# A change to a kernel

A Trainium2 kernel in Tile for eight cores. Each change is traced through the code before it is run; then its result is given, and at the end why.

## The inputs

From the reference program:

~~~python
D_MODEL = 2048
BATCH = 1
SEQ = 256
DEPTH = 2
CHUNK = 64
N_GROUPS = 4
W_G = D_MODEL // N_GROUPS
D_MIX = N_GROUPS * W_G
GMLP_BLOCK = 128
GMLP_HEADS = 4
GMLP_HEAD_DIM = W_G // GMLP_HEADS
MLA_NOPE = 128
MLA_ROPE = 64
MLA_V = 128
MLA_HEADS = W_G // MLA_V
Q_LORA = 3 * D_MODEL // 16
KV_LORA = D_MODEL // 8
ROPE_THETA = 10000.0
Q_BLOCK = 128
SCONV_K = 3
CONF_K = 31
D_FF = 11 * D_MODEL // 4
FFN_K = 3
LN_EPS = 1e-5
RMS_EPS = 1e-6
ALPHA = (2.0 * DEPTH) ** 0.25
BETA = (8.0 * DEPTH) ** -0.25
IN_WIDTHS = (2 * W_G, Q_LORA, KV_LORA, MLA_ROPE, W_G, W_G, W_G, 2 * W_G)
IN_COLS = sum(IN_WIDTHS)
IN_SPLITS = tuple(sum(IN_WIDTHS[:i + 1]) for i in range(len(IN_WIDTHS) - 1))
kernel_name = "hybrid_headgroup_streaming_encoder"
~~~

The reference program's inputs, by name, type and shape, before any split over the cores:

~~~text
x: bfloat16 [1, 256, 2048]
c: bfloat16 [1, 2048]
w_mod: bfloat16 [2, 2048, 12288]
b_mod: bfloat16 [2, 12288]
w_in: bfloat16 [2, 2048, 4288]
gmlp_ln_g: bfloat16 [2, 512]
gmlp_ln_b: bfloat16 [2, 512]
gmlp_w_s: bfloat16 [2, 4, 128, 128]
gmlp_b_s: bfloat16 [2, 4, 128]
mla_q_norm: bfloat16 [2, 384]
mla_w_uq: bfloat16 [2, 384, 768]
mla_kv_norm: bfloat16 [2, 256]
mla_w_ukv: bfloat16 [2, 256, 1024]
sconv_w: bfloat16 [2, 3, 512]
conf_w_dw: bfloat16 [2, 31, 512]
conf_b_dw: bfloat16 [2, 512]
conf_ln_g: bfloat16 [2, 512]
conf_ln_b: bfloat16 [2, 512]
w_out: bfloat16 [2, 2048, 2048]
post_mix_g: bfloat16 [2, 2048]
post_mix_b: bfloat16 [2, 2048]
ffn_w_up: bfloat16 [2, 2048, 11264]
ffn_w_conv: bfloat16 [2, 3, 5632]
ffn_b_conv: bfloat16 [2, 5632]
ffn_w_down: bfloat16 [2, 5632, 2048]
post_ffn_g: bfloat16 [2, 2048]
post_ffn_b: bfloat16 [2, 2048]
~~~

## The kernel

This version passes the check below. Parts that the changes do not touch are left out, as marked.

~~~python
import math
import numpy as np
import concourse.bass as bass
from concourse import mybir
BF = mybir.dt.bfloat16
FH = mybir.dt.float16
F32 = mybir.dt.float32
ALU = mybir.AluOpType
ACT = mybir.ActivationFunctionType
AX = mybir.AxisListType
ALL = ("core_a", "core_b", "hbm")
HEAD = ("core_a", "core_b")
GROUPS = [list(range(8))]
D = 2048
T = 128
NH = 2
DEPTH = 2
ALPHA = (2.0 * DEPTH) ** 0.25
GC = 0.7978845608028654
NEG = -1e30
def input_shard_spec():
    last8 = (None, ALL)
# ... lines 23 to 43 left out
def _tables():
# ... lines 45 to 50 left out
    cs = np.concatenate([cos, cos, -sin, sin], 0)
    rope = np.concatenate([c4, s4, cs], 1).astype(np.float32)
    perm = np.zeros((128, 8, 128), np.float32)
    for m in range(64):
        for dst, src in ((m, m), (64 + m, (m + 32) % 64)):
            perm[96 + src % 8, src // 8, dst] = 1.0
    ident = np.eye(128, dtype=np.float32)
    mask = np.zeros((128, 256), np.float32)
# ... lines 59 to 62 left out
    sel[64:96, 1] = 1.0 / 256
    sel[0:64, 2] = 1.0 / 512
    sel[0, 3] = 0.0
    sel[:, 4] = 1.0
    f32 = np.concatenate([rope, ident], 1)
    b16 = np.concatenate([ident, perm.reshape(128, 1024), mask, sel], 1)
    return f32, b16
class K:
    pass
def kernel(tc, ins, outs):
    nc = tc.nc
    out = outs[0]
    f32np, b16np = _tables()
    tabf_d = nc.inline_tensor(f32np, name="tabf")
    tabb_d = nc.inline_tensor(b16np, name="tabb")
    pid = nc.sync.partition_id()
    V, S, P, PE = nc.vector, nc.scalar, nc.gpsimd, nc.tensor
    import contextlib
    with contextlib.ExitStack() as es:
        cp = es.enter_context(tc.sbuf_pool(name="cp", bufs=1))
        wp = es.enter_context(tc.sbuf_pool(name="wp", bufs=1))
        ap_ = es.enter_context(tc.sbuf_pool(name="ap", bufs=2))
        psb = es.enter_context(tc.psum_pool(name="psb", bufs=4))
        pss = es.enter_context(tc.psum_pool(name="pss", bufs=4))
        def ct(shape, dt, name):
            return cp.tile(shape, dt, name=name)
        def at(shape, dt, tag, bufs=1):
            return ap_.tile(shape, dt, name=tag, tag=tag, bufs=bufs)
        def big(shape=(128, 512), dt=F32):
            return psb.tile(list(shape), dt, name="big", tag="big")
        def small(shape, dt=F32):
            return pss.tile(list(shape), dt, name="small", tag="small")
        S.preload_act_table_set("natural_log_exp_and_others")
        def collect(dst, src, pat, stream, kind="repeat"):
            with tc.collective(
                replica_groups=GROUPS, shared_outs=[dst], sems=1, stream=stream
            ) as cc:
                (rs,) = cc.sems
                inc = cc.remote_dma_broadcast_einops(dst, src, remote_sem=rs, **{kind: pat})
                cc.wait_inc(rs, inc, acquire=[dst])
        wloads = []
        def wdma(o, i):
            ins_ = nc.sync.dma_start(out=o, in_=i)
            if len(wloads) >= 3:
                tc.add_manual_dep(
                    ins_.ins,
                    wloads[-3].ins.name,
                    mybir.DependencyInfo(mybir.DependencyClass.Sync, mybir.DependencyReason.DATA),
                    reason="window",
                )
            wloads.append(ins_)
            return ins_
        cT = ct([128, 16], BF, "cT")
        nc.sync.dma_start(out=cT[:], in_=ins["c"][0].rearrange("(p k) -> p k", k=16))
        xin = ct([128, 2, 256], BF, "xin")
        nc.sync.dma_start(out=xin[:], in_=ins["x"][0].rearrange("(h p) d -> p h d", p=128))
        modw = {}
        def load_mod(l, m):
            v = ins["w_mod"][l].rearrange("(p k) c -> p k c", k=16)
            modw[l, m] = []
            for q in range(2):
                w = wp.tile([128, 8, 256], BF, name="wmod", tag="wmod", bufs=3)
                wdma(w[:], v[:, 8 * q : 8 * q + 8, bass.ds(pid * 256 + m * 2048, 256)])
                modw[l, m].append(w)
        tabb = ct([128, 128 + 1024 + 256 + 8], BF, "tabb")
        P.dma_start(out=tabb[:], in_=tabb_d[:, :])
        tabf = ct([128, 896], F32, "tabf")
        S.dma_start(out=tabf[:], in_=tabf_d[:, :])
        C4, S4, CS = tabf[:, 0:256], tabf[:, 256:512], tabf[:, 512:768]
        identf = tabf[:, 768:896]
        identb = tabb[:, 0:128]
        perm = tabb[:, 128:1152].rearrange("p (r m) -> p r m", r=8)
        mkq, mkk = tabb[:, 1152:1280], tabb[:, 1280:1408]
        selb = tabb[:, 1408:1416]
        load_mod(0, 0)
        load_mod(0, 1)
        vr = ct([20, 256], BF, "vr")
        spid = S.partition_id()
        for l in range(2):
            S.dma_start(
                out=vr[6 * l : 6 * l + 6, :],
                in_=ins["b_mod"][l].rearrange("(m c) -> m c", m=6)[:, bass.ds(spid * 256, 256)],
            )
        for i, nm in enumerate(["post_mix_g", "post_mix_b", "post_ffn_g", "post_ffn_b"]):
            S.dma_start(out=vr[12 + 2 * i : 14 + 2 * i, :], in_=ins[nm][:, :])
        cr = ct([72, 128], BF, "cr")
        V.memset(cr[:], 0.0)
        for l in range(2):
            S.dma_start(out=cr[31 * l : 31 * l + 31, 0:64], in_=ins["conf_w_dw"][l])
            S.dma_start(out=cr[31 * l + 28 : 31 * l + 31, 64:128], in_=ins["sconv_w"][l])
        for i, nm in enumerate(["gmlp_ln_g", "conf_b_dw", "conf_ln_g", "conf_ln_b"]):
            S.dma_start(out=cr[62 + 2 * i : 64 + 2 * i, 0:64], in_=ins[nm][:, :])
        fr = ct([8, 704], BF, "fr")
        for l in range(2):
            S.dma_start(out=fr[3 * l : 3 * l + 3, :], in_=ins["ffn_w_conv"][l])
        S.dma_start(out=fr[6:8, :], in_=ins["ffn_b_conv"][:, :])
        ws_in = ct([128, 2, 128], BF, "ws_in")
        for l in range(2):
            S.dma_start(out=ws_in[:, l, :], in_=ins["gmlp_w_s"][l, 0])
        bsr = ct([128, 2, 128], BF, "bsr")
        V.memset(bsr[:], 0.0)
        S.dma_start(out=bsr[0:1, :, :], in_=ins["gmlp_b_s"][:, 0, :].unsqueeze(0))
        gb_b = ct([128, 2, 64], BF, "gb_b")
        S.dma_start(out=gb_b[:], in_=ins["gmlp_ln_b"][:, :].unsqueeze(0).broadcast_to([128, 2, 64]))
        gn = ct([128, 2, 8], BF, "gn")
        V.memset(gn[:], 0.0)
        for l in range(2):
            S.dma_start(out=gn[0:48, l, :], in_=ins["mla_q_norm"][l].rearrange("(r p) -> p r", p=48))
            S.dma_start(out=gn[64:96, l, :], in_=ins["mla_kv_norm"][l].rearrange("(r p) -> p r", p=32))
        w_in_t, w_o_t, w_q_t, w_k_t = [], [], [], []
        def load_win(l):
            w = wp.tile([128, 16, 552], BF, name="win", tag="win", bufs=1)
            V.memset(w[:, :, 496:512], 0.0)
            v = ins["w_in"][l].rearrange("(k p) c -> p k c", p=128)
            segs = [
                (448, 1024, 48, 48), (512, 1408, 32, 32), (544, 1664, 8, 8),
                (0, 0, 64, 64), (64, 1728, 64, 64), (128, 3776, 64, 64), (192, 2240, 64, 64),
                (256, 3264, 64, 64), (320, 2752, 64, 64), (384, 512, 64, 64),
            ]
            for dst, base, mul, n in segs:
                wdma(w[:, :, dst : dst + n], v[:, :, bass.ds(pid * mul + base, n)])
            w_in_t.append(w)
        def load_mla(l):
            wq = wp.tile([128, 8, 384], FH, name="wq", tag="wq", bufs=1)
            wk = wp.tile([128, 8, 192], FH, name="wk", tag="wk", bufs=1)
            wr = wp.tile([128, 8, 192], BF, name="wr", tag="wr", bufs=1)
            V.memset(wq[:], 0.0)
            V.memset(wk[:], 0.0)
            v = ins["mla_w_uq"][l].rearrange("(r p) c -> p r c", p=48)
            wdma(wr[0:48], v)
            kv = ins["mla_w_ukv"][l].rearrange("(r p) c -> p r c", p=32)
            h = pid // 2
            wdma(wr[64:96, :, 0:128], kv[:, :, bass.ds(h * 256, 128)])
            wdma(wr[64:96, :, 128:192], kv[:, :, bass.ds(h * 128 + pid * 64 + 128, 64)])
            g = gn[0:48, l, :].unsqueeze(2).broadcast_to([48, 8, 192])
            V.tensor_tensor(wq[0:48, :, 0:192], wr[0:48], g, ALU.mult)
            gk = gn[64:96, l, :].unsqueeze(2).broadcast_to([32, 8, 192])
            V.tensor_tensor(wk[64:96, :, :], wr[64:96, :, :], gk, ALU.mult)
            V.tensor_copy(wq[0:48, :, 192:256], wq[0:48, :, 128:192])
            for o in (256, 320):
                V.tensor_copy(wq[0:48, :, o : o + 32], wq[0:48, :, 160:192])
                V.tensor_copy(wq[0:48, :, o + 32 : o + 64], wq[0:48, :, 128:160])
            w_q_t.append(wq)
            w_k_t.append(wk)
        def load_wout(l):
            w = wp.tile([128, 8, 2, 256], BF, name="wo", tag="wo", bufs=1)
            for j, half, grp in ((0, 0, 0), (0, 1, 2), (1, 0, 3), (1, 1, 1)):
                wdma(
                    w[64 * half : 64 * half + 64, :, j, :],
                    ins["w_out"][l, 512 * grp : 512 * grp + 512, :].rearrange("(r p) c -> p r c", p=64),
                )
            w_o_t.append(w)
        def load_up(l):
            v = ins["ffn_w_up"][l].rearrange("(k p) c -> p k c", p=128)
            ch = []
            for q in range(4):
                w = wp.tile([128, 4, 2, 704], BF, name="wup", tag="wup", bufs=4)
                for g in range(2):
                    wdma(w[:, :, g, :], v[:, 4 * q : 4 * q + 4, bass.ds(pid * 704 + g * 5632, 704)])
                ch.append(w)
            return ch
        def combine_up(ch):
            w = wp.tile([128, 16, 2, 64], BF, name="wcomb", tag="wcomb", bufs=1)
            for q in range(4):
                V.tensor_copy(w[:, 4 * q : 4 * q + 4, :, :], ch[q][:, :, :, 640:704])
            return w
        wd_last = ct([128, 2048], BF, "wdl")
        P.memset(wd_last[64:128, :], 0.0)
        def load_down(l):
            v = ins["ffn_w_down"][l]
            ch = []
            for q in range(5):
                w = wp.tile([128, 2048], BF, name="wdn", tag="wdn", bufs=5)
                wdma(w[:], v[128 * q : 128 * q + 128, :])
                ch.append(w)
            wdma(wd_last[0:64, :], v[640:704, :])
            ch.append(wd_last)
            return ch
        def transpose(dst_ps, src, kpart):
            PE.transpose(dst_ps, src, identb[0:kpart, 0:kpart])
        identh = ct([128, 128], FH, "identh")
        V.tensor_copy(identh[:], identb)
        eps_ln = ct([128, 1], F32, "eps_ln")
        V.memset(eps_ln[:], 1e-5)
        eps_rms = ct([128, 1], F32, "eps_rms")
        V.memset(eps_rms[:], 1e-6)
        ones_b = ct([128, 128], BF, "ones_b")
        V.memset(ones_b[:], 1.0)
        vcol = ct([128, 2, 20], F32, "vcol")
        pv = small([128, 2, 32], BF)
        for j in range(2):
            transpose(pv[:, j, 0:20], vr[:, 128 * j : 128 * j + 128], 20)
        V.tensor_copy(vcol[:], pv[:, :, 0:20])
        ccol = ct([128, 72], F32, "ccol")
        pc = small([128, 72], BF)
        transpose(pc[:], cr[0:72, :], 72)
        V.tensor_copy(ccol[:], pc[:])
        ccolb = ct([128, 64], BF, "ccolb")
        V.tensor_copy(ccolb[:], pc[:, 0:64])
        fcol = ct([128, 6, 8], F32, "fcol")
        V.memset(fcol[:], 0.0)
        pf = small([128, 6, 8], BF)
        for i in range(6):
            n = 128 if i < 5 else 64
            transpose(pf[0:n, i, :], fr[:, 128 * i : 128 * i + n], 8)
        V.tensor_copy(fcol[:, 0:5, :], pf[:, 0:5, :])
        V.tensor_copy(fcol[0:64, 5, :], pf[0:64, 5, :])
        ce = ct([128, 16], F32, "ce")
        S.activation(ce[:], cT[:], ACT.Exp, scale=-1.0)
        V.tensor_scalar(ce[:], ce[:], 1.0, None, ALU.add)
        V.reciprocal(ce[:], ce[:])
        V.tensor_tensor(ce[:], cT[:], ce[:], ALU.mult)
        cact = ct([128, 16, 2], BF, "cact")
        V.tensor_copy(cact[:, :, 0], ce[:])
        V.tensor_tensor(cact[:, :, 1], ce[:], cact[:, :, 0], ALU.subtract)
        wsT = ct([128, 2, 128], BF, "wsT")
        pw = small([128, 2, 128], BF)
        for l in range(2):
            transpose(pw[:, l, :], ws_in[:, l, :], 128)
        V.tensor_copy(wsT[:], pw[:])
        V.memset(wsT[64:128, :, 0:64], 0.0)
# ... lines 284 to 287 left out
        for l in range(2):
            pt = small([64, 128])
            PE.matmul(pt[:], gb_b[:, l, :], wsT[:, l, :], start=True, stop=False)
            PE.matmul(pt[:], one0[:], bsr[:, l, :], start=False, stop=True)
            V.tensor_copy(trow[0:64, l, :], pt[:])
        cd = []
        def build_taps(l):
            t_ = wp.tile([128, 31, 128], BF, name="cd", tag="cd", bufs=1)
            V.tensor_tensor(
                t_[:],
                identb.unsqueeze(1).broadcast_to([128, 31, 128]),
                ccolb[:, 31 * l : 31 * l + 31].unsqueeze(2).broadcast_to([128, 31, 128]),
                ALU.mult,
            )
            cd.append(t_)
        build_taps(0)
        wst = {}
        for n, (l, nm) in enumerate([(0, "mix"), (0, "ffn"), (1, "mix"), (1, "ffn")]):
            g = vcol[:, :, 12 + l if nm == "mix" else 16 + l]
            b = vcol[:, :, 14 + l if nm == "mix" else 18 + l]
            t_ = ct([128, 2, 8], BF, f"wst{n}")
            inv = 1.0 / D
            V.memset(t_[:, :, 0:1], inv)
            V.tensor_scalar(t_[:, :, 1], g, inv, None, ALU.mult)
            V.scalar_tensor_tensor(t_[:, :, 2], g, inv, g, ALU.mult, ALU.mult)
            V.scalar_tensor_tensor(t_[:, :, 3], g, inv, b, ALU.mult, ALU.mult)
            V.tensor_scalar(t_[:, :, 4], b, inv, None, ALU.mult)
            V.scalar_tensor_tensor(t_[:, :, 5], b, inv, b, ALU.mult, ALU.mult)
            wst[l, nm] = t_
        xh = [ct([128, 30 + 256], FH, f"xh{l}") for l in range(2)]
        gbuf = [ct([128, 6, 2 + 256], FH, "gb")] * 2
        kT = [ct([128, 256], FH, f"kT{l}") for l in range(2)]
        krT = [ct([128, 256], FH, f"krT{l}") for l in range(2)]
        vT = [ct([128, 2, 128], FH, f"vT{l}") for l in range(2)]
        for l in range(2):
            P.memset(xh[l][:, 0:30], 0.0)
            P.memset(vT[l][:, :, 0:64], 0.0)
        P.memset(gbuf[0][:, :, 0:2], 0.0)
        vn = [ct([128, 128], FH, f"vn{h}") for h in range(2)]
        hid = [ct([128, 6, T], BF, f"hid{h}") for h in range(2)]
        for h in range(2):
# ... lines 329 to 331 left out
        def mod_part(l, ms):
            pm = small([128, len(ms), 2, 2])
            for a, m in enumerate(ms):
                w = modw[l, m]
                for j in range(2):
                    for k in range(16):
                        PE.matmul(
                            pm[:, a, j, :], w[k // 8][:, k % 8, 128 * j : 128 * j + 128], cact[:, k, :],
                            start=(k == 0), stop=(k == 15),
                        )
            for a, m in enumerate(ms):
                t_ = ct([128, 2], F32, f"mod{l}_{m}")
                bias = vcol[:, :, 6 * l + m]
                V.scalar_tensor_tensor(t_[:], pm[:, a, :, 0], 1.0 if m in (1, 2, 4, 5) else 0.0, bias, ALU.add, ALU.add)
                V.tensor_tensor(t_[:], t_[:], pm[:, a, :, 1], ALU.add)
                mod[l, m] = t_
        def rstd(dst, negvar, eps):
            n = dst.shape[1]
            lnv = at([128, n], F32, "lnv", 4)
            S.activation(lnv[:], negvar, ACT.Ln, scale=-1.0, bias=eps)
            S.activation(dst, lnv[:], ACT.Exp, scale=-0.5)
        def bcast_rows(ps, cols):
            for i, c in enumerate(cols):
                PE.matmul(ps[:, i, :], c.broadcast_to([128, 128]), identf, start=True, stop=True)
        hall = [ct([128, 16, T], FH, f"hall{h}") for h in range(2)]
        yall = [ct([128, 16, T], FH, f"yall{h}") for h in range(2)]
        rsum = [yall[h][:].rearrange("p (r j) t -> p r (j t)", j=2) for h in range(2)]
# ... lines 359 to 362 left out
        def norm(h, z, post, pre):
# ... lines 364 to 416 left out
            if post:
# ... lines 418 to 424 left out
                for j in range(2):
                    V.tensor_scalar(x1[:, j, :], n[:, j, :], post[0][:, j : j + 1], post[1][:, j : j + 1], ALU.mult, ALU.add)
            if not pre:
                return x1
            pb2 = small([128, 2, 128])
            bcast_rows(pb2, list(pre_c))
            bc = lambda p, i: p[:, i : i + 1, :].broadcast_to([128, 2, T])
            m = at([128, 2, T], F32, "m")
            V.tensor_tensor(m[:], x1[:], bc(pb2, 0), ALU.mult)
            V.tensor_tensor(m[:], m[:], bc(pb2, 1), ALU.add)
            hm = at([128, 2, T], FH, f"hm{h}")
            for j in range(2):
                V.tensor_scalar(hm[:, j, :], m[:, j, :], pre[0][:, j : j + 1], pre[1][:, j : j + 1], ALU.mult, ALU.add)
            collect(hall[h][:].rearrange("p (r j) t -> p r (j t)", j=2), hm[:].rearrange("p j t -> p (j t)"), "R p f -> S p R f", f"h{h}")
            a = at([128, 2, T], F32, f"ax{h}")
            S.mul(a[:], x1[:], ALPHA)
            ax[h] = a
            return x1
        def sigm(dst, e):
            V.tensor_scalar(dst, e, 1.0, None, ALU.add)
            V.reciprocal(dst, dst)
        def gelu(src, n, tag, h):
            a = at([128, n], F32, f"ga{tag}{h}")
            b = at([128, n], F32, f"gb{tag}{h}")
            p = src.shape[0]
            A, B = a[0:p, :], b[0:p, :]
            S.activation(A, src, ACT.Square)
            V.tensor_scalar(A, A, 2 * GC * 0.044715, 2 * GC, ALU.mult, ALU.add)
            V.tensor_tensor(A, A, src, ALU.mult)
            S.activation(A, A, ACT.Exp, scale=-1.0)
            sigm(A, A)
            V.tensor_tensor(B, src, A, ALU.mult)
            return B
        def mixers(l, h):
            t0 = T * h
            H, W = hall[h], w_in_t[l]
            def proj(dst, lo, n):
                for k in range(16):
                    PE.matmul(dst, W[:, k, lo : lo + n], H[:, k, :], start=(k == 0), stop=(k == 15))
            pl = big([104, T])
            proj(pl[:], 448, 104)
            lm = at([128, T], FH, f"lm{h}")
            S.copy(lm[0:104, :], pl[:])
            collect(lall[h][0:104], lm[0:104, :], "R p f -> S p R f", f"l{h}")
            m2 = big([128, T])
            proj(m2[:], 128, 128)
            m3 = big([128, T])
            proj(m3[:], 256, 128)
            pvv = small([128, 64])
            for k in range(16):
                PE.matmul(pvv[:], H[:, k, :], W[:, k, 384:448], start=(k == 0), stop=(k == 15))
            m1 = big([128, T])
            proj(m1[:], 0, 128)
            sg = at([128, T], F32, "sg")
            S.activation(sg[0:64, :], m2[0:64, :], ACT.Exp, scale=-1.0)
            S.copy(sg[64:128, :], m2[64:128, :])
            sigm(sg[0:64, :], sg[0:64, :])
            V.tensor_tensor(xh[l][:, 30 + t0 : 30 + t0 + T], sg[:], m3[:], ALU.mult)
            gv = gelu(pvv[:], 64, "v", h)
            cs = at([128, 4], F32, f"cs{h}")
            jk = at([128, 64], F32, "jk")
            S.activation(jk[:], gv, ACT.Copy, scale=1.0 / 512, accum_out=cs[:, 0:1])
            S.activation(jk[:], gv, ACT.Square, scale=512.0**-0.5, accum_out=cs[:, 1:2])
            pcv = small([128, T])
            for k in range(31):
                PE.matmul(pcv[:], cd[l][:, k, :], xh[l][:, t0 + k : t0 + k + T], start=(k == 0), stop=(k == 30))
            Y = at([128, 2, T], FH, f"Y{h}")
            sb = at([128, T], F32, "sb")
            S.copy(sb[64:128, :], m1[64:128, :])
            yd = at([128, T], FH, f"yd{h}")
            S.activation(yd[:], pcv[:], ACT.Identity, bias=ccol[:, 64 + l : 65 + l])
            yq = at([128, T], BF, "yq")
            S.activation(yq[:], yd[:], ACT.Square)
# ... lines 498 to 504 left out
            LA = lall[h]
# ... lines 506 to 519 left out
            wq, wk = w_q_t[l], w_k_t[l]
            def lat(dst, w, lo, n=128):
                for R in range(8):
                    PE.matmul(dst, w[0:104, R, lo : lo + n], LA[0:104, R, :], start=(R == 0), stop=(R == 7))
# ... lines 524 to 572 left out
            V.tensor_tensor(nv[:, 0:2], s2[:, :, 0], s2[:, :, 0], ALU.mult)
            V.tensor_tensor(nv[:, 2:4], nv[:, 0:2], s2[:, :, 1], ALU.subtract)
            rstd(nv[:, 4:6], nv[:, 2:4], eps_ln[:])
            V.scalar_tensor_tensor(nv[:, 6:8], s2[:, :, 0], -1.0, nv[:, 4:6], ALU.mult, ALU.mult)
            V.tensor_scalar(vn[h][:, 0:64], gv, nv[:, 4:5], nv[:, 6:7], ALU.mult, ALU.add)
            pcb = small([128, 2, 128])
            bcast_rows(pcb, [nv[:, 5:6], nv[:, 7:8]])
            pmx = small([128, T])
            PE.matmul(pmx[:], vn[h][:], wsT[:, l, :], start=True, stop=True)
            ya = at([128, T], F32, "ya")
            V.scalar_tensor_tensor(ya[0:64, :], pmx[0:64, :], ccol[0:64, 62 + l : 63 + l], trow[0:64, l, :], ALU.mult, ALU.add)
            V.tensor_tensor(Y[0:64, 0, :], ya[0:64, :], gu, ALU.mult)
            yn = at([128, T], F32, "yn")
            N = yn[0:64, :]
            V.tensor_tensor(N, yd[0:64, :], pcb[0:64, 0, :], ALU.mult)
            V.tensor_tensor(N, N, pcb[0:64, 1, :], ALU.add)
            V.tensor_scalar(N, N, ccol[0:64, 66 + l : 67 + l], ccol[0:64, 68 + l : 69 + l], ALU.mult, ALU.add)
            ye = at([128, T], F32, "ye")
            S.activation(ye[0:64, :], N, ACT.Exp, scale=-1.0)
            sigm(ye[0:64, :], ye[0:64, :])
            V.tensor_tensor(Y[0:64, 1, :], N, ye[0:64, :], ALU.mult)
            collect(yall[h][:].rearrange("p (r j) t -> p r (j t)", j=2), Y[:].rearrange("p j t -> p (j t)"), "R p f -> S p R f", f"h{h}")
        def resid(h, ps, gate):
            z = at([128, 2, T], F32, f"z{h}")
            for j in range(2):
                V.scalar_tensor_tensor(z[:, j, :], ps[:, j, :], gate[:, j : j + 1], ax[h][:, j, :], ALU.mult, ALU.add)
            return z
        def out_proj(l, h):
            W = w_o_t[l]
            ps = big([128, 2, T])
            for j in range(2):
                for k in range(16):
                    PE.matmul(ps[:, j, :], W[:, k // 2, k % 2, 128 * j : 128 * j + 128], yall[h][:, k, :], start=(k == 0), stop=(k == 15))
            return resid(h, ps, mod[l, 2])
        def ffn_up(l, h, W, WC):
            H = hall[h]
            t0 = T * h
            for i in (5, 0, 1, 2, 3, 4):
                if i == 5:
                    pg = big([128, T])
                    for k in range(16):
                        PE.matmul(pg[:], WC[:, k, :, :].rearrange("p g c -> p (g c)"), H[:, k, :], start=(k == 0), stop=(k == 15))
                    n = 64
                    gp, vp = pg[0:64, :], pg[64:128, :]
                else:
                    n = 128
                    pg = big([128, T])
                    for k in range(16):
                        PE.matmul(pg[:], W[k // 4][:, k % 4, 0, 128 * i : 128 * i + 128], H[:, k, :], start=(k == 0), stop=(k == 15))
                    pv_ = big([128, T])
                    for k in range(16):
                        PE.matmul(pv_[:], W[k // 4][:, k % 4, 1, 128 * i : 128 * i + 128], H[:, k, :], start=(k == 0), stop=(k == 15))
                    gp, vp = pg[:], pv_[:]
                G = gbuf[l]
                fc = lambda c: fcol[0:n, i, c : c + 1]
                S.copy(G[0:n, i, 2 + t0 : 2 + t0 + T], gp)
                a = at([128, T], F32, "fa", 2)[0:n, :]
                S.activation(a, gp, ACT.Identity, scale=fc(3 * l + 2), bias=fc(6 + l))
                V.scalar_tensor_tensor(a, G[0:n, i, 1 + t0 : 1 + t0 + T], fc(3 * l + 1), a, ALU.mult, ALU.add)
                V.scalar_tensor_tensor(a, G[0:n, i, t0 : t0 + T], fc(3 * l), a, ALU.mult, ALU.add)
                e = at([128, T], F32, "fe", 2)[0:n, :]
                S.activation(e, a, ACT.Exp, scale=-1.0)
                sigm(e, e)
                V.tensor_tensor(a, a, vp, ALU.mult)
                V.tensor_tensor(hid[h][0:n, i, :], a, e, ALU.mult)
        def ffn_down(l, h, W):
            dm = at([128, 8, 2, T], FH, "dm")
            for b in range(4):
                ps = big([128, 4, T])
                for m in range(4):
                    c0 = 128 * (4 * b + m)
                    for n_, i in enumerate((5, 0, 1, 2, 3, 4)):
                        PE.matmul(ps[:, m, :], W[i][:, c0 : c0 + 128], hid[h][:, i, :], start=(n_ == 0), stop=(n_ == 5))
                dst = dm[:, 2 * b : 2 * b + 2, :, :].rearrange("p s j t -> p (s j) t")
                if b % 2:
                    S.copy(dst, ps[:])
                else:
                    V.tensor_copy(dst, ps[:])
            collect(rsum[h], dm[:].rearrange("p s j t -> p s (j t)"), "R p S f -> S p R f", f"h{h}", "rearrange")
            pz = big([128, 2, T])
            for R in range(8):
                PE.matmul(pz[:].rearrange("p j t -> p (j t)"), identh[:], rsum[h][:, R, :], start=(R == 0), stop=(R == 7))
            return resid(h, pz, mod[l, 5])
        def final(h, x1):
            xb = at([128, 2, T], BF, f"xb{h}")
            V.tensor_copy(xb[:], x1[:])
            po = small([128, 2, 128], BF)
            for j in range(2):
                transpose(po[:, j, :], xb[:, j, :], 128)
            fm = at([128, 256], BF, f"fm{h}")
            V.tensor_copy(fm[:], po[:].rearrange("p j d -> p (j d)"))
            fo = yall[h][:].rearrange("p (r j) t -> p r (j t)", j=2).bitcast(BF)
            collect(fo, fm[:], "R p f -> S p R f", f"h{h}")
            nc.sync.dma_start(out=out[0, T * h : T * h + T, :], in_=yall[h][:].rearrange("p k t -> p (k t)").bitcast(BF))
        load_win(0)
        load_mla(0)
        load_mod(0, 2)
        load_wout(0)
        load_mod(0, 3)
        load_mod(0, 4)
        wup = load_up(0)
        load_mod(0, 5)
        wdn = load_down(0)
        z0 = []
        for h in range(2):
            px = small([128, 2, T], BF)
            for j in range(2):
                transpose(px[:, j, :], xin[:, h, 128 * j : 128 * j + 128], 128)
            z = at([128, 2, T], F32, f"z{h}")
            V.tensor_copy(z[:], px[:])
            z0.append(z)
        mod_part(0, (0, 1))
        for h in range(2):
            norm(h, z0[h], None, (mod[0, 1], mod[0, 0]))
        for l in range(2):
            nxt = None
            for h in range(2):
                mixers(l, h)
            mod_part(l, (2,))
            mod_part(l, (3, 4))
            pg, pb = vcol[:, :, 12 + l], vcol[:, :, 14 + l]
            for h in range(2):
                z = out_proj(l, h)
                norm(h, z, (pg, pb, wst[l, "mix"]), (mod[l, 4], mod[l, 3]))
            mod_part(l, (5,))
            if l == 0:
                load_mod(1, 0)
                load_mod(1, 1)
                load_win(1)
                load_mla(1)
                build_taps(1)
            wcomb = combine_up(wup)
            for h in range(2):
                ffn_up(l, h, wup, wcomb)
            if l == 0:
                mod_part(1, (0, 1))
                load_mod(1, 2)
                load_wout(1)
                load_mod(1, 3)
                load_mod(1, 4)
                nup = load_up(1)
            pg, pb = vcol[:, :, 16 + l], vcol[:, :, 18 + l]
            for h in range(2):
                z = ffn_down(l, h, wdn)
                if l == 0:
                    norm(h, z, (pg, pb, wst[l, "ffn"]), (mod[1, 1], mod[1, 0]))
                else:
                    x1 = norm(h, z, (pg, pb, wst[l, "ffn"]), None)
                    final(h, x1)
            if l == 0:
                load_mod(1, 5)
                wdn = load_down(1)
                wup = nup
~~~

## The check

Each version is built for the chip and then run in the instruction-level simulator with its race detector on. The run must end, and the outputs must be finite and agree with the reference within bounds. A version can fail by a data race, a semaphore race, a deadlock, NaN or inf, wrong values, a read of memory that it has not written, or a refusal by the build. The simulator fills memory that was never written with NaN and refuses most reads of bytes that still belong to an earlier tile. Tile gives a tile its slot at its first write; tiles of one tag take their slots in the order in which the code first writes them, while other ready work may be reordered; a deadlock over slots is found when the kernel is built. The race detector takes semaphore waits and drains, with what follows from them, as order. Queue order serves between TensorE's matmuls and transposes, except in the row-tile case below; on another engine it does not order a compute instruction's write after an earlier compute instruction's read, whatever the distance. It also counts as data races, when nothing orders them, two engines on one PSUM bank and 32-partition quadrant, reads included; two matmuls from different row tiles of one tiling mode into one bank and quadrant; and two Pool instructions in which different Q7 cores both read or both write the same 16 partitions, the cores being counted from each operand's start partition. A wait on an engine's compute instruction covers its earlier compute instructions. Most reads of SBUF or PSUM bytes last written under another tensor's name are refused, padding included.

## Change 1, to the kernel above

~~~diff
--- before.py
+++ after.py
@@ -119,15 +119,15 @@
         modw = {}
         def load_mod(l, m):
             v = ins["w_mod"][l].rearrange("(p k) c -> p k c", k=16)
-            modw[l, m] = []
+            w = wp.tile([128, 16, 256], BF, name="wup", tag="wup", bufs=5)
             for q in range(2):
-                w = wp.tile([128, 8, 256], BF, name="wmod", tag="wmod", bufs=3)
-                wdma(w[:], v[:, 8 * q : 8 * q + 8, bass.ds(pid * 256 + m * 2048, 256)])
-                modw[l, m].append(w)
+                wdma(w[:, 8 * q : 8 * q + 8, :], v[:, 8 * q : 8 * q + 8, bass.ds(pid * 256 + m * 2048, 256)])
+            modw[l, m] = w
         tabb = ct([128, 128 + 1024 + 256 + 8], BF, "tabb")
-        P.dma_start(out=tabb[:], in_=tabb_d[:, :])
+        S.dma_start(out=tabb[:, 0:128], in_=tabb_d[:, 0:128])
         tabf = ct([128, 896], F32, "tabf")
-        S.dma_start(out=tabf[:], in_=tabf_d[:, :])
+        S.dma_start(out=tabf[:, 768:896], in_=tabf_d[:, 768:896])
+        P.dma_start(out=tabb[:, 128:1416], in_=tabb_d[:, 128:1416])
         C4, S4, CS = tabf[:, 0:256], tabf[:, 256:512], tabf[:, 512:768]
         identf = tabf[:, 768:896]
         identb = tabb[:, 0:128]
@@ -146,33 +146,44 @@
         for i, nm in enumerate(["post_mix_g", "post_mix_b", "post_ffn_g", "post_ffn_b"]):
             S.dma_start(out=vr[12 + 2 * i : 14 + 2 * i, :], in_=ins[nm][:, :])
         cr = ct([72, 128], BF, "cr")
-        V.memset(cr[:], 0.0)
-        for l in range(2):
-            S.dma_start(out=cr[31 * l : 31 * l + 31, 0:64], in_=ins["conf_w_dw"][l])
-            S.dma_start(out=cr[31 * l + 28 : 31 * l + 31, 64:128], in_=ins["sconv_w"][l])
+        P.memset(cr[:], 0.0)
+        for l in range(2):
+            P.dma_start(out=cr[31 * l : 31 * l + 31, 0:64], in_=ins["conf_w_dw"][l])
+            P.dma_start(out=cr[31 * l + 28 : 31 * l + 31, 64:128], in_=ins["sconv_w"][l])
         for i, nm in enumerate(["gmlp_ln_g", "conf_b_dw", "conf_ln_g", "conf_ln_b"]):
-            S.dma_start(out=cr[62 + 2 * i : 64 + 2 * i, 0:64], in_=ins[nm][:, :])
+            P.dma_start(out=cr[62 + 2 * i : 64 + 2 * i, 0:64], in_=ins[nm][:, :])
         fr = ct([8, 704], BF, "fr")
         for l in range(2):
-            S.dma_start(out=fr[3 * l : 3 * l + 3, :], in_=ins["ffn_w_conv"][l])
-        S.dma_start(out=fr[6:8, :], in_=ins["ffn_b_conv"][:, :])
+            P.dma_start(out=fr[3 * l : 3 * l + 3, :], in_=ins["ffn_w_conv"][l])
+        P.dma_start(out=fr[6:8, :], in_=ins["ffn_b_conv"][:, :])
         ws_in = ct([128, 2, 128], BF, "ws_in")
         for l in range(2):
-            S.dma_start(out=ws_in[:, l, :], in_=ins["gmlp_w_s"][l, 0])
+            P.dma_start(out=ws_in[:, l, :], in_=ins["gmlp_w_s"][l, 0])
         bsr = ct([128, 2, 128], BF, "bsr")
-        V.memset(bsr[:], 0.0)
-        S.dma_start(out=bsr[0:1, :, :], in_=ins["gmlp_b_s"][:, 0, :].unsqueeze(0))
+        P.memset(bsr[:], 0.0)
+        P.dma_start(out=bsr[0:1, :, :], in_=ins["gmlp_b_s"][:, 0, :].unsqueeze(0))
         gb_b = ct([128, 2, 64], BF, "gb_b")
-        S.dma_start(out=gb_b[:], in_=ins["gmlp_ln_b"][:, :].unsqueeze(0).broadcast_to([128, 2, 64]))
+        P.dma_start(out=gb_b[:], in_=ins["gmlp_ln_b"][:, :].unsqueeze(0).broadcast_to([128, 2, 64]))
         gn = ct([128, 2, 8], BF, "gn")
-        V.memset(gn[:], 0.0)
-        for l in range(2):
-            S.dma_start(out=gn[0:48, l, :], in_=ins["mla_q_norm"][l].rearrange("(r p) -> p r", p=48))
-            S.dma_start(out=gn[64:96, l, :], in_=ins["mla_kv_norm"][l].rearrange("(r p) -> p r", p=32))
+        P.memset(gn[:], 0.0)
+        for l in range(2):
+            P.dma_start(out=gn[0:48, l, :], in_=ins["mla_q_norm"][l].rearrange("(r p) -> p r", p=48))
+            P.dma_start(out=gn[64:96, l, :], in_=ins["mla_kv_norm"][l].rearrange("(r p) -> p r", p=32))
+        gnf = ct([128, 2, 8], F32, "gnf")
+        P.tensor_copy(gnf[:], gn[:])
+        P.dma_start(out=tabf[:, 0:768], in_=tabf_d[:, 0:768])
         w_in_t, w_o_t, w_q_t, w_k_t = [], [], [], []
+        win_ = ct([128, 16, 552], BF, "win")
+        P.memset(win_[:, :, 496:512], 0.0)
+        wq_ = ct([128, 8, 384], FH, "wq")
+        wk_ = ct([128, 8, 192], FH, "wk")
+        wr_ = ct([128, 8, 192], BF, "wr")
+        cd_ = ct([128, 31, 128], BF, "cd")
+        P.memset(wk_[0:64], 0.0)
+        for R in range(0, 8, 2):
+            P.memset(wq_[:, R : R + 2, :], 0.0)
         def load_win(l):
-            w = wp.tile([128, 16, 552], BF, name="win", tag="win", bufs=1)
-            V.memset(w[:, :, 496:512], 0.0)
+            w = win_
             v = ins["w_in"][l].rearrange("(k p) c -> p k c", p=128)
             segs = [
                 (448, 1024, 48, 48), (512, 1408, 32, 32), (544, 1664, 8, 8),
@@ -183,21 +194,16 @@
                 wdma(w[:, :, dst : dst + n], v[:, :, bass.ds(pid * mul + base, n)])
             w_in_t.append(w)
         def load_mla(l):
-            wq = wp.tile([128, 8, 384], FH, name="wq", tag="wq", bufs=1)
-            wk = wp.tile([128, 8, 192], FH, name="wk", tag="wk", bufs=1)
-            wr = wp.tile([128, 8, 192], BF, name="wr", tag="wr", bufs=1)
-            V.memset(wq[:], 0.0)
-            V.memset(wk[:], 0.0)
+            wq, wk, wr = wq_, wk_, wr_
             v = ins["mla_w_uq"][l].rearrange("(r p) c -> p r c", p=48)
             wdma(wr[0:48], v)
             kv = ins["mla_w_ukv"][l].rearrange("(r p) c -> p r c", p=32)
             h = pid // 2
             wdma(wr[64:96, :, 0:128], kv[:, :, bass.ds(h * 256, 128)])
             wdma(wr[64:96, :, 128:192], kv[:, :, bass.ds(h * 128 + pid * 64 + 128, 64)])
-            g = gn[0:48, l, :].unsqueeze(2).broadcast_to([48, 8, 192])
-            V.tensor_tensor(wq[0:48, :, 0:192], wr[0:48], g, ALU.mult)
-            gk = gn[64:96, l, :].unsqueeze(2).broadcast_to([32, 8, 192])
-            V.tensor_tensor(wk[64:96, :, :], wr[64:96, :, :], gk, ALU.mult)
+            for R in range(8):
+                S.activation(wq[0:48, R, 0:192], wr[0:48, R, :], ACT.Copy, scale=gnf[0:48, l, R : R + 1])
+                S.activation(wk[64:96, R, :], wr[64:96, R, :], ACT.Copy, scale=gnf[64:96, l, R : R + 1])
             V.tensor_copy(wq[0:48, :, 192:256], wq[0:48, :, 128:192])
             for o in (256, 320):
                 V.tensor_copy(wq[0:48, :, o : o + 32], wq[0:48, :, 160:192])
@@ -216,7 +222,7 @@
             v = ins["ffn_w_up"][l].rearrange("(k p) c -> p k c", p=128)
             ch = []
             for q in range(4):
-                w = wp.tile([128, 4, 2, 704], BF, name="wup", tag="wup", bufs=4)
+                w = wp.tile([128, 4, 2, 704], BF, name="wup", tag="wup", bufs=5)
                 for g in range(2):
                     wdma(w[:, :, g, :], v[:, 4 * q : 4 * q + 4, bass.ds(pid * 704 + g * 5632, 704)])
                 ch.append(w)
@@ -248,6 +254,19 @@
         V.memset(eps_rms[:], 1e-6)
         ones_b = ct([128, 128], BF, "ones_b")
         V.memset(ones_b[:], 1.0)
+        one_f = ct([128, 1], F32, "one_f")
+        V.memset(one_f[:], 1.0)
+        def sigm(t):
+            S.activation(t, t, ACT.Exp, scale=-1.0)
+            S.activation(t, t, ACT.Ln, bias=one_f[0 : t.shape[0], :])
+            S.activation(t, t, ACT.Exp, scale=-1.0)
+        ce = ct([128, 16], F32, "ce")
+        V.tensor_scalar(ce[:], cT[:], -40.0, None, ALU.max)
+        sigm(ce[:])
+        V.tensor_tensor(ce[:], cT[:], ce[:], ALU.mult)
+        cact = ct([128, 16, 2], BF, "cact")
+        V.tensor_copy(cact[:, :, 0], ce[:])
+        V.tensor_tensor(cact[:, :, 1], ce[:], cact[:, :, 0], ALU.subtract)
         vcol = ct([128, 2, 20], F32, "vcol")
         pv = small([128, 2, 32], BF)
         for j in range(2):
@@ -257,8 +276,6 @@
         pc = small([128, 72], BF)
         transpose(pc[:], cr[0:72, :], 72)
         V.tensor_copy(ccol[:], pc[:])
-        ccolb = ct([128, 64], BF, "ccolb")
-        V.tensor_copy(ccolb[:], pc[:, 0:64])
         fcol = ct([128, 6, 8], F32, "fcol")
         V.memset(fcol[:], 0.0)
         pf = small([128, 6, 8], BF)
@@ -267,14 +284,6 @@
             transpose(pf[0:n, i, :], fr[:, 128 * i : 128 * i + n], 8)
         V.tensor_copy(fcol[:, 0:5, :], pf[:, 0:5, :])
         V.tensor_copy(fcol[0:64, 5, :], pf[0:64, 5, :])
-        ce = ct([128, 16], F32, "ce")
-        S.activation(ce[:], cT[:], ACT.Exp, scale=-1.0)
-        V.tensor_scalar(ce[:], ce[:], 1.0, None, ALU.add)
-        V.reciprocal(ce[:], ce[:])
-        V.tensor_tensor(ce[:], cT[:], ce[:], ALU.mult)
-        cact = ct([128, 16, 2], BF, "cact")
-        V.tensor_copy(cact[:, :, 0], ce[:])
-        V.tensor_tensor(cact[:, :, 1], ce[:], cact[:, :, 0], ALU.subtract)
         wsT = ct([128, 2, 128], BF, "wsT")
         pw = small([128, 2, 128], BF)
         for l in range(2):
@@ -292,14 +301,9 @@
             V.tensor_copy(trow[0:64, l, :], pt[:])
         cd = []
         def build_taps(l):
-            t_ = wp.tile([128, 31, 128], BF, name="cd", tag="cd", bufs=1)
-            V.tensor_tensor(
-                t_[:],
-                identb.unsqueeze(1).broadcast_to([128, 31, 128]),
-                ccolb[:, 31 * l : 31 * l + 31].unsqueeze(2).broadcast_to([128, 31, 128]),
-                ALU.mult,
-            )
-            cd.append(t_)
+            for k in range(31):
+                S.activation(cd_[:, k, :], identb, ACT.Copy, scale=ccol[:, 31 * l + k : 31 * l + k + 1])
+            cd.append(cd_)
         build_taps(0)
         wst = {}
         for n, (l, nm) in enumerate([(0, "mix"), (0, "ffn"), (1, "mix"), (1, "ffn")]):
@@ -336,7 +340,7 @@
                 for j in range(2):
                     for k in range(16):
                         PE.matmul(
-                            pm[:, a, j, :], w[k // 8][:, k % 8, 128 * j : 128 * j + 128], cact[:, k, :],
+                            pm[:, a, j, :], w[:, k, 128 * j : 128 * j + 128], cact[:, k, :],
                             start=(k == 0), stop=(k == 15),
                         )
             for a, m in enumerate(ms):
@@ -440,9 +444,6 @@
             S.mul(a[:], x1[:], ALPHA)
             ax[h] = a
             return x1
-        def sigm(dst, e):
-            V.tensor_scalar(dst, e, 1.0, None, ALU.add)
-            V.reciprocal(dst, dst)
         def gelu(src, n, tag, h):
             a = at([128, n], F32, f"ga{tag}{h}")
             b = at([128, n], F32, f"gb{tag}{h}")
@@ -451,8 +452,8 @@
             S.activation(A, src, ACT.Square)
             V.tensor_scalar(A, A, 2 * GC * 0.044715, 2 * GC, ALU.mult, ALU.add)
             V.tensor_tensor(A, A, src, ALU.mult)
-            S.activation(A, A, ACT.Exp, scale=-1.0)
-            sigm(A, A)
+            V.tensor_scalar(A, A, -40.0, None, ALU.max)
+            sigm(A)
             V.tensor_tensor(B, src, A, ALU.mult)
             return B
         def mixers(l, h):
@@ -476,9 +477,9 @@
             m1 = big([128, T])
             proj(m1[:], 0, 128)
             sg = at([128, T], F32, "sg")
-            S.activation(sg[0:64, :], m2[0:64, :], ACT.Exp, scale=-1.0)
+            V.tensor_scalar(sg[0:64, :], m2[0:64, :], -40.0, None, ALU.max)
             S.copy(sg[64:128, :], m2[64:128, :])
-            sigm(sg[0:64, :], sg[0:64, :])
+            sigm(sg[0:64, :])
             V.tensor_tensor(xh[l][:, 30 + t0 : 30 + t0 + T], sg[:], m3[:], ALU.mult)
             gv = gelu(pvv[:], 64, "v", h)
             cs = at([128, 4], F32, f"cs{h}")
@@ -588,8 +589,8 @@
             V.tensor_tensor(N, N, pcb[0:64, 1, :], ALU.add)
             V.tensor_scalar(N, N, ccol[0:64, 66 + l : 67 + l], ccol[0:64, 68 + l : 69 + l], ALU.mult, ALU.add)
             ye = at([128, T], F32, "ye")
-            S.activation(ye[0:64, :], N, ACT.Exp, scale=-1.0)
-            sigm(ye[0:64, :], ye[0:64, :])
+            V.tensor_scalar(ye[0:64, :], N, -40.0, None, ALU.max)
+            sigm(ye[0:64, :])
             V.tensor_tensor(Y[0:64, 1, :], N, ye[0:64, :], ALU.mult)
             collect(yall[h][:].rearrange("p (r j) t -> p r (j t)", j=2), Y[:].rearrange("p j t -> p (j t)"), "R p f -> S p R f", f"h{h}")
         def resid(h, ps, gate):
@@ -631,8 +632,8 @@
                 V.scalar_tensor_tensor(a, G[0:n, i, 1 + t0 : 1 + t0 + T], fc(3 * l + 1), a, ALU.mult, ALU.add)
                 V.scalar_tensor_tensor(a, G[0:n, i, t0 : t0 + T], fc(3 * l), a, ALU.mult, ALU.add)
                 e = at([128, T], F32, "fe", 2)[0:n, :]
-                S.activation(e, a, ACT.Exp, scale=-1.0)
-                sigm(e, e)
+                V.tensor_scalar(e, a, -40.0, None, ALU.max)
+                sigm(e)
                 V.tensor_tensor(a, a, vp, ALU.mult)
                 V.tensor_tensor(hid[h][0:n, i, :], a, e, ALU.mult)
         def ffn_down(l, h, W):
@@ -664,15 +665,15 @@
             fo = yall[h][:].rearrange("p (r j) t -> p r (j t)", j=2).bitcast(BF)
             collect(fo, fm[:], "R p f -> S p R f", f"h{h}")
             nc.sync.dma_start(out=out[0, T * h : T * h + T, :], in_=yall[h][:].rearrange("p k t -> p (k t)").bitcast(BF))
-        load_win(0)
-        load_mla(0)
-        load_mod(0, 2)
-        load_wout(0)
-        load_mod(0, 3)
-        load_mod(0, 4)
-        wup = load_up(0)
-        load_mod(0, 5)
-        wdn = load_down(0)
+        def load_layer(l):
+            load_win(l)
+            load_mla(l)
+            load_mod(l, 2)
+            load_wout(l)
+            for m in (3, 4, 5):
+                load_mod(l, m)
+            return load_up(l), load_down(l)
+        wup, wdn = load_layer(0)
         z0 = []
         for h in range(2):
             px = small([128, 2, T], BF)
@@ -681,45 +682,38 @@
             z = at([128, 2, T], F32, f"z{h}")
             V.tensor_copy(z[:], px[:])
             z0.append(z)
-        mod_part(0, (0, 1))
+        mod_part(0, (0,))
+        mod_part(0, (1,))
         for h in range(2):
             norm(h, z0[h], None, (mod[0, 1], mod[0, 0]))
         for l in range(2):
-            nxt = None
-            for h in range(2):
-                mixers(l, h)
+            mixers(l, 0)
             mod_part(l, (2,))
-            mod_part(l, (3, 4))
+            mixers(l, 1)
+            for m in (3, 4, 5):
+                mod_part(l, (m,))
             pg, pb = vcol[:, :, 12 + l], vcol[:, :, 14 + l]
             for h in range(2):
                 z = out_proj(l, h)
                 norm(h, z, (pg, pb, wst[l, "mix"]), (mod[l, 4], mod[l, 3]))
-            mod_part(l, (5,))
-            if l == 0:
-                load_mod(1, 0)
-                load_mod(1, 1)
-                load_win(1)
-                load_mla(1)
-                build_taps(1)
             wcomb = combine_up(wup)
             for h in range(2):
                 ffn_up(l, h, wup, wcomb)
             if l == 0:
-                mod_part(1, (0, 1))
-                load_mod(1, 2)
-                load_wout(1)
-                load_mod(1, 3)
-                load_mod(1, 4)
-                nup = load_up(1)
+                load_mod(1, 0)
+                load_mod(1, 1)
+                mod_part(1, (0,))
+                mod_part(1, (1,))
+                wdn0 = wdn
+                wup, wdn = load_layer(1)
+                build_taps(1)
+            else:
+                wdn0 = wdn
             pg, pb = vcol[:, :, 16 + l], vcol[:, :, 18 + l]
             for h in range(2):
-                z = ffn_down(l, h, wdn)
+                z = ffn_down(l, h, wdn0)
                 if l == 0:
                     norm(h, z, (pg, pb, wst[l, "ffn"]), (mod[1, 1], mod[1, 0]))
                 else:
                     x1 = norm(h, z, (pg, pb, wst[l, "ffn"]), None)
                     final(h, x1)
-            if l == 0:
-                load_mod(1, 5)
-                wdn = load_down(1)
-                wup = nup
~~~

### Trace

1. Hunks in order.
 - `load_mod`: one `[128,16,256]` tile per (l, m) in tag `wup` (bufs=5) replaces two `wmod` tiles.
 - Tables: `tabb[:, 0:128]` and `tabf[:, 768:896]` move to the S queue, the rest of `tabb` stays on P, and `tabf[:, 0:768]` goes to P later.
 - Small loads and memsets (`cr`, `fr`, `ws_in`, `bsr`, `gb_b`, `gn`) move to P; new `gnf`.
 - `win_`, `wq_`, `wk_`, `wr_`, `cd_` become single `cp` tiles with one-time memsets.
 - `load_mla` and `build_taps` scale through `S.activation(..., ACT.Copy, scale=column)`; `ccolb` goes.
 - `load_up` uses bufs=5.
 - `sigm` becomes Exp, Ln, Exp on S after a clamp at -40; `ce` and `cact` move earlier.
 - `mod_part` indexes `w[:, k, ...]`.
 - `load_layer`: mods 2 to 5 precede `load_up` and `load_down`. In the main loop, layer 1's loads move before layer 0's `ffn_down`.

2. Mod tiles. Per partition a mod tile is 16·256·2 = 8192 bytes and an up chunk 4·2·704·2 = 11264, so a slot is 11264. Old tags: 4·11264 + 3·4096 = 57344; new: 5·11264 = 56320. `ccolb` frees 128 bytes and `gnf` adds 64; the moved weights keep their sizes. Space shrinks. `w[:, k, 128*j : 128*j+128]` with k from 0 to 15 covers what `w[k // 8][:, k % 8, ...]` covered.

3. Slots of `wup`, layer 0. First writes run mod0, mod1, mod2, mod3, mod4, mod5, q0, q1, q2, q3. The first five take slots 1 to 5. mod5 takes mod0's after `mod_part(0, (0,))`, q0 takes mod1's, q1 waits for `mod_part(0, (2,))`, and q2 and q3 wait for mod3 and mod4. Do those readers need anything queued behind q0? `mixers(0, 0)` uses win and mla loads, queued earlier; mod 3 and 4 need themselves and `cact`. `wo` is also queued before the mods 3 to 5. In layer 1, mod(1,0) takes mod5's slot and mod(1,1) takes q0's after both `ffn_up` calls, which stand earlier. For layer 0 no cycle arises in this tag.

4. Table loads. The new line is `S.dma_start(out=tabb[:, 0:128], in_=tabb_d[:, 0:128])`. What dtype is the source? `tabb_d = nc.inline_tensor(b16np, name="tabb")` passes no dtype, so the array decides it. `b16 = np.concatenate([ident, perm.reshape(128, 1024), mask, sel], 1)` joins `ident` (`dtype=np.float32`), `perm` (`np.float32`) and `mask` (`np.float32`). The dtype of `sel` is set in lines left out, but joining it with float32 arrays cannot give a 2-byte float. The concatenate is followed directly by `return f32, b16`, with no cast. `tabb_d` is therefore a 4-byte tensor while `tabb` is `BF`.

5. The copy is thus a dtype cast. Before the change it was `P.dma_start(out=tabb[:], in_=tabb_d[:, :])`, on the Pool queue. The DMA page of the Trainium skill states that a cast during DMA is available only on the software path issued from GpSimd, that DMAs issued from ACT or SP are the hardware path, and that the restriction is enforced at build time. The new line issues a float32 to bf16 copy from the Scalar queue, so the builder has an operand pair that this engine may not take. The sibling `S.dma_start(out=tabf[:, 768:896], ...)` is float32 to float32 and legal. `P.dma_start(out=tabb[:, 128:1416], ...)` casts on P and is legal.

6. Small loads on P. These sources went through the S queue into `BF` tiles before, so they are not casts; issuing them from P is allowed. The memsets of `cr`, `bsr` and `gn` precede their DMAs in the code, and Tile tracks that overlap. `P.tensor_copy(gnf[:], gn[:])` reads SBUF only, and `gn` is fully written by its memset.

7. `wk_` is zeroed on 0:64 only, while the original zeroed all. `lat` reads `w[0:104]` across 192 columns. Rows 64:96 are written by the S activations; rows 96:104 need a writer. Those eight rows of `wk_` are named by no printed write: `P.memset(wk_[0:64], 0.0)` ends at 64 and `wk[64:96, R, :]` ends at 96. `lat`'s callers are left out, but if one takes `wk` through it, never-written rows (NaN) are read in the simulator. A further writer may stand in the lines left out, so this stays a probable fault that only a run would meet.

8. `wq_` is zeroed whole, two R at a time, and rows 0:48 are then rewritten. For `win_`, columns 496:512 are zeroed once and no segment touches them: 448+48 = 496, and the next segment starts at 512. For layer 1 the reload of these single tiles is a later write against layer 0's reads, ordered by Tile's tracking.

9. `sigm`. With the input clamped at -40, exp(40) is about 2.4e17, and Ln of 1 plus that is near 40, finite in fp32. For large positive inputs exp(-x) goes to 0, Ln(1) = 0 and Exp(0) = 1. `one_f[0 : t.shape[0], :]` is written by `V.memset(one_f[:], 1.0)` before its first use. Values stay finite. `natural_log_exp_and_others` holds both functions.

10. `load_layer(1)` ahead of `ffn_down(0)`. `load_down(1)` writes five `wdn` tiles (bufs=5) and then `wdma(wd_last[0:64, :], v[640:704, :])`. `wdn0` keeps the old list, but its element 5 is the single `wd_last`. Layer 0's `ffn_down` therefore follows layer 1's write of `wd_last` in code order and must wait for it. That DMA carries the window edge on `wloads[-3]`, which is layer 1's `wdn` q=2. The q=2 load needs the slot of layer 0's q=2, freed only after the last of layer 0's `ffn_down` matmuls that read it. Layer 0's `ffn_down` matmuls run `(5, 0, 1, 2, 3, 4)`, with `W[5]` first.

11. The chain closes: matmul on `wd_last`, layer 1's `wd_last` load, layer 1's q=2 load, release of layer 0's q=2, layer 0's `ffn_down` matmuls. No schedule breaks it. This is a certain deadlock over slots, found when the whole graph is scheduled on leaving the Tile context.

12. Ranking. Three places remain. The cast on the Scalar queue is refused where the instruction is created, among the first lines traced. The slot cycle would be found only by the later scheduling stage. The rows 96:104 of `wk_` would matter only at run time. The first failure met is forecast to be a build refusal of the bf16-from-float32 DMA on S; the cycle is what would be met if that line were let through.

Verdict before the run: the build refuses it (chance of passing: 2 in 100).

### Result

The version was refused by the build.

~~~text
ValueError: only gpsimd can initiate dmas that cast (dtypes that differ, or float32r to float32r), but attempted to cast in_=AP(tensor=DRamTensorHandle(name='tabb', shape=VecI64([128, 1416]), dtype=dt.float32, base_partition=0, manual_sbuf_range=None, manual_base_name=None, donated_from=None), offset=0, ap=[[1416, 128], [1, 128]], const_val=None, runtime_checks=(), dep_tracking_offset=None) to out=AP(tensor=Tile(name='tabb_116', shape=VecI64([128, 1416]), dtype=dt.bfloat16, base_partition=0, manual_sbuf_range=None, manual_base_name=None, donated_from=None), offset=0, ap=[[1416, 128], [1, 128]], const_val=None, runtime_checks=(), dep_tracking_offset=None)
~~~

## Trying a fix

Steps 4 and 5 found it: `in_` is `tabb`, float32, `out` is `tabb_116`, bfloat16, both [1416, 128], [1, 128], queued by `S.dma_start`; the copy needs `P`. Steps 10, 11 and 7 name the `wd_last` cycle and rows 96:104 of `wk_`; both are mended too.

~~~diff
--- before.py
+++ after.py
@@ -125,5 +125,5 @@
             modw[l, m] = w
         tabb = ct([128, 128 + 1024 + 256 + 8], BF, "tabb")
-        S.dma_start(out=tabb[:, 0:128], in_=tabb_d[:, 0:128])
+        P.dma_start(out=tabb[:, 0:128], in_=tabb_d[:, 0:128])
         tabf = ct([128, 896], F32, "tabf")
         S.dma_start(out=tabf[:, 768:896], in_=tabf_d[:, 768:896])
@@ -180,5 +180,5 @@
         wr_ = ct([128, 8, 192], BF, "wr")
         cd_ = ct([128, 31, 128], BF, "cd")
-        P.memset(wk_[0:64], 0.0)
+        P.memset(wk_[:], 0.0)
         for R in range(0, 8, 2):
             P.memset(wq_[:, R : R + 2, :], 0.0)
@@ -242,7 +242,8 @@
                 wdma(w[:], v[128 * q : 128 * q + 128, :])
                 ch.append(w)
-            wdma(wd_last[0:64, :], v[640:704, :])
             ch.append(wd_last)
             return ch
+        def load_last(l):
+            wdma(wd_last[0:64, :], ins["ffn_w_down"][l][640:704, :])
         def transpose(dst_ps, src, kpart):
             PE.transpose(dst_ps, src, identb[0:kpart, 0:kpart])
@@ -675,4 +676,5 @@
             return load_up(l), load_down(l)
         wup, wdn = load_layer(0)
+        load_last(0)
         z0 = []
         for h in range(2):
@@ -718,2 +720,4 @@
                     x1 = norm(h, z, (pg, pb, wst[l, "ffn"]), None)
                     final(h, x1)
+            if l == 0:
+                load_last(1)
~~~

The cast goes to Pool. `load_last(1)` stands after both layer 0 `ffn_down` calls, so they read layer 0's rows and wait on no later `wdn` load; no space is added. The full memset defines rows 96:104. The five `wup` slots, shared by mods and up chunks, show no cycle. The main risk is an unseen fault in left-out lines or in `ACT.Copy` with a column scale. Chance of passing: 73 in 100.

The patched version passed the check.

The passing run confirms that the refusal is gone and that the patched version as a whole is sound for the check; it was not run on a chip. The patch cures the cast by returning that piece to the gpsimd queue, which gives up the move of the bf16 identity load to scalar; the `tabf` piece stays there. The `wd_last` and `wk_` hunks were not tested alone, so no run shows either fault.

## Why change 1 failed

A DMA that casts may be issued only from gpsimd: the message states the rule, and the DMA page of the Trainium skill gives it as enforced at build time. Before the change, `P.dma_start(out=tabb[:], in_=tabb_d[:, :])` loaded the whole table from that queue, which protected the cast. An inline tensor takes its dtype from its array.

On a chip. The build refuses this version, so no program exists and nothing reaches a chip.

The trace in hindsight. Three statements of step 1 are inexact. The piece `tabf[:, 768:896]` does not move to the S queue: the old `S.dma_start(out=tabf[:], in_=tabf_d[:, :])` already loaded it there. Of the five single `cp` tiles only `win_`, `wq_` and `wk_` have a memset; `wr_` and `cd_` have none. The third is its last sentence. Of layer 1's loads only `load_mod(1, 5)` and `load_down(1)` move from after layer 0's `ffn_down` to before it; the others already stood before it. Step 2 also leaves out `one_f`, which adds 4 bytes per partition before padding. In step 7, one call of `lat` reads `n` columns from `lo`, 128 by default, and not all 192. The verdict rests on none of these. Steps 4 and 5 decided it.

The `wd_last` cycle of steps 10 and 11 follows from the printed lines but was never met; the build stopped earlier. Step 10 misses a second fault of the same order: layer 0's `ffn_down` would multiply by layer 1's rows of `wd_last`, so without the cycle the values would be wrong. Step 7, on rows 96:104 of `wk_`, rests on `lat` callers that are left out and was not met either. The patched version has neither condition, so its pass does not settle whether either would have failed. It keeps the order of `load_layer(1)` ahead of `ffn_down` and defers only the `wd_last` load.

To carry over. When a change issues a DMA from any queue but gpsimd's, compare the dtypes of source and destination, taking an inline table's dtype from the array that builds it: a copy that casts, float32r to float32r included, may only be issued from gpsimd.
